# A change to a kernel

A Trainium2 kernel in raw Bass. Each change is traced through the code before it is run; then its result is given, and at the end why.

## The inputs

From the reference program:

~~~python
D_MODEL = 1024
BATCH = 1
SEQ = 512
DEPTH = 2
N_META = 16
ROPE_THETA = 500000.0
EPS = 1e-6
Q_BLOCK = 128
CHUNK = 128
NEG = -1e30
MLA_HEADS = 8
MLA_NOPE = 64
MLA_ROPE = 32
MLA_QK = MLA_NOPE + MLA_ROPE
MLA_V = 64
MLA_Q_RANK = 384
MLA_KV_RANK = 256
SSD_HEADS = 8
SSD_HEAD_DIM = 64
SSD_INNER = SSD_HEADS * SSD_HEAD_DIM
SSD_GROUPS = 2
SSD_STATE = 64
SSD_CONV = 5
SSD_CONV_CH = SSD_INNER + 2 * SSD_GROUPS * SSD_STATE
DIFF_HEADS = 4
DIFF_QK = 64
DIFF_V = 2 * DIFF_QK
DIFF_ROPE = DIFF_QK // 4
MLSTM_HEADS = 4
MLSTM_QK = 64
MLSTM_V = 128
D_MIX = MLA_HEADS * MLA_V + SSD_INNER + DIFF_HEADS * DIFF_V + MLSTM_HEADS * MLSTM_V
D_FF = -(-8 * D_MODEL // (3 * 256)) * 256
IN_COLS = sum(IN_SPLITS)
kernel_name = 'hybrid_mla_ssd_diff_mlstm_encoder'
~~~

The reference program's inputs, by name, type and shape:

~~~text
x: float32 [1, 512, 1024]
meta_tokens: float32 [16, 1024]
attn_norm_g: float32 [2, 1024]
w_in: float32 [2, 1024, 5056]
mla_q_norm_g: float32 [2, 384]
mla_kv_norm_g: float32 [2, 256]
mla_w_uq: float32 [2, 384, 768]
mla_w_ukv: float32 [2, 256, 1024]
mla_q_head_g: float32 [2, 96]
mla_k_head_g: float32 [2, 96]
mla_out_g: float32 [2, 512]
ssd_conv_w: float32 [2, 5, 768]
ssd_conv_b: float32 [2, 768]
ssd_dt_bias: float32 [2, 2, 8]
ssd_a_log: float32 [2, 2, 8]
ssd_d: float32 [2, 8]
ssd_norm_g: float32 [2, 512]
diff_q_head_g: float32 [2, 64]
diff_k_head_g: float32 [2, 64]
diff_lambda: float32 [2, 4, 64]
diff_out_g: float32 [2, 128]
mlstm_i_bias: float32 [2, 2, 4]
mlstm_f_bias: float32 [2, 2, 4]
mlstm_out_g: float32 [2, 128]
w_out: float32 [2, 2048, 1024]
ffn_norm_g: float32 [2, 1024]
w_ffn_in: float32 [2, 1024, 5632]
w_ffn_out: float32 [2, 2816, 1024]
~~~

## The kernel

This version passes the check below. Parts that the changes do not touch are left out, as marked.

~~~python
from contextlib import ExitStack
import numpy as np
import concourse.bass as bass
from concourse import mybir
FP32 = mybir.dt.float32
FP32R = mybir.dt.float32r
ALU = mybir.AluOpType
ACT = mybir.ActivationFunctionType
AX = mybir.AxisListType
DEPTH, D_MODEL, N_META, SEQ = 2, 1024, 16, 512
EPS, NEG = 1e-6, -1e30
P = 128
T = N_META + SEQ
HALF = T // 2
KD = D_MODEL // P
TILES = [(i * P, min(P, T - i * P)) for i in range(-(-T // P))]
NT = len(TILES)
WIDE = NT * P
MLA_H, MLA_NOPE, MLA_ROPE, MLA_V = 8, 64, 32, 64
MLA_QK = MLA_NOPE + MLA_ROPE
Q_RANK, KV_RANK = 384, 256
SSD_H, SSD_P, SSD_G, SSD_N, TAPS = 8, 64, 2, 64, 5
DIFF_H, DIFF_QK, DIFF_V, DIFF_ROPE = 4, 64, 128, 16
ML_H, ML_QK, ML_V = 4, 64, 128
# ... lines 25 to 27 left out
XS, BM, CM, MISC, ZT, MO, DQ, DK, MQ, MK, MV, CQ, CKV, DV = 0, 4, 5, 6, 7, 11, 15, 19, 23, 25, 27, 31, 34, 36
N_IN = 40
G_SSD, G_ML = 15, 31
SLOT = KD * P
# ... lines 32 to 35 left out
RAW = 2
PARTS = 2
N_RAW = N_SLOT + 1
UQ_HEADS = 3
# ... lines 40 to 46 stand in the diff
C_ML, C_DT, C_NM = 2 * SSD_H, NDEC, NDEC + 2 * SSD_H
NCOL = C_NM + 2 * ML_H
def layout(fields):
    at, out = 0, {}
# ... lines 51 to 57 left out
PARAM, N_PARAM = layout([("attn_g", KD), ("ffn_g", KD), ("q_g", 3), ("kv_g", 2), ("qh_g", 1), ("kh_g", 1), ("mla_out_g", 4),
                         ("conv_w", 6 * TAPS), ("conv_b", 6), ("ssd_g", 4), ("ssd_d", SSD_H), ("dq_g", 1), ("dk_g", 1),
                         ("diff_out_g", 1), ("ml_out_g", 1), ("bias", 1), ("a_log", 1), ("i_bias", 1), ("lam", 4 * DIFF_QK),
                         ("lambda_init", 2)])
# ... lines 62 to 69 stand in the diff
TR_X, TR_OS, TR_MV, TR_OM, TR_DV, TR_OA, TR_OD = range(0, 7 * NT, NT)
class Signal:
    def __init__(self, sem, per):
        self.sem, self.per = sem, per
    def at(self, layer, k):
        return layer * self.per + k
def trunk(nc, x_t, w_stream, w_heads, params, consts, out):
    ctx = ExitStack()
    with ctx:
# ... lines 79 to 82 left out
        def signal(name, per):
            return Signal(ctx.enter_context(nc.semaphore(name)), per)
        h = sb("h", [P, KD, T])
        proj_at = nc.sbuf_base
        proj = sb("proj", [P, N_IN * T])
        proj_r = overlaid("proj_r", [P, N_IN * T], FP32R, proj_at)
        mix = sb("mix", [P, KM * T], FP32R)
        raw = sb("raw", [P, RAW, SLOT])
# ... lines 91 to 97 left out
        sq = sb("sq", [P, 2, T])
        rstd = sb("rstd", [P, T])
        rstd2 = sb("rstd2", [P, T])
# ... lines 101 to 119 left out
        eps = sb("eps", [P, 1])
# ... lines 121 to 124 left out
        def C(name, rows_=slice(0, P)):
            return con[rows_, CONST[name][0]:CONST[name][1]]
        def par_at(layer, name, i=0, n=1, rows_=slice(0, P)):
            a = PARAM[name][0] + i
            return par[rows_, layer, a:a + n]
        def tile_of(buf, k, a=0, b=T, rows_=slice(0, P)):
            return buf[rows_, k * T + a:k * T + b]
        def halves(ap):
            return ap.rearrange("p (a b) -> p a b", b=HALF)
        def pair(p, rows_=slice(0, P)):
            return pb[rows_, 2 * p:2 * p + 2, 0:HALF]
# ... lines 136 to 143 left out
        o_ml = o_dif = o_tok
        v_mla = v_dif = x_tok
        def cb(g, j, a, b, rows_):
            if j == NT - 1:
                return (qh[rows_, 1, a:b], kh[rows_, 1, a:b])[g]
            return tile_of(proj, (XS, DV)[g] + j, a, b, rows_)
# ... lines 150 to 172 left out
        def att(n):
# ... lines 174 to 179 left out
            return (tile_of(proj, DQ + hd // 2, i * P, (i + 1) * P, r), tile_of(proj, DK + hd // 2, rows_=r),
                    lambda j: v_dif[0:TILES[j][1], j, (hd // 2) * DIFF_V:(hd // 2 + 1) * DIFF_V], DIFF_V, DIFF_QK ** -0.5, i, hd)
        def prepare(prep, n, stages=range(6)):
            hd, i = n // NT, n % NT
# ... lines 184 to 189 stand in the diff
                return 2
            if G_ML <= g < G_OUT2:
# ... lines 192 to 208 left out
        mixed = signal("mixed", KM)
# ... lines 210 to 215 stand in the diff
        rs_used = signal("rs_used", 8 + 1 + 2 + 2 * MLA_H)
# ... lines 217 to 220 left out
        o_sig = signal("o_sig", 4)
# ... lines 222 to 234 left out
        cb_ready = signal("cb_ready", 2 * NT)
# ... lines 236 to 248 left out
        v_ready = signal("v_ready", NT)
# ... lines 250 to 269 left out
        def _(sp):
# ... lines 271 to 294 left out
        def _(pool):
# ... lines 296 to 307 left out
            for l in range(DEPTH):
                for s in range(N_SLOT):
# ... lines 310 to 315 left out
                    if s == N_IN - 1:
                        pool.wait_ge(w_used.sem, w_used.at(l, N_IN))
                        pool.wait_ge(rs_used.sem, rs_used.at(l, 9))
                        pool.wait_ge(tr_evac.sem, tr_evac.at(l, TR_OM + NT))
                        for k in range(KD):
                            lead, other = mixed_parts(k)
                            nc.gpsimd.tensor_copy(lead, tile_of(proj, MIXED[k])).then_inc(mixed_lead.sem, 1)
# ... lines 323 to 326 left out
                    if 0 <= t < 8:
                        pool.wait_ge(rs_used.sem, rs_used.at(l, t + 1))
                        pool.wait_ge(rot_ready.sem, rot_ready.at(l, t + 1))
                        nc.gpsimd.tensor_tensor(tile_of(proj, DQ + t), tile_of(proj, DQ + t), C("cos_d"),
                                                ALU.mult).then_inc(qcos.sem, 1)
        @block.tensor
        def _(pe):
            def product(p, lhs_t, rhs, start, stop, rows_=slice(0, P)):
                for a in range(2):
# ... lines 336 to 345 stand in the diff
                for k in range(k0, k1):
                    s = g + k // KD if g < G_FOUT else S_FOUT + 3 * (g - G_FOUT) + k // KD
# ... lines 348 to 359 left out
            def dense(l, g, operand):
                pe.wait_ge(evac.sem, evac.at(l, max(g - 2, 0)))
# ... lines 362 to 366 left out
            def row_bcast(l, u, p):
                pe.wait_ge(e_raw.sem, e_raw.at(l, u * NT))
                r = C("rowsel")[:, unit(u)[2]:unit(u)[2] + 1].to_broadcast([P, P])
                product(p, r, rows, True, True).then_inc(rowb.sem, 1)
# ... lines 371 to 381 left out
            def to_features(buf):
                def one(b, f, i):
                    w = TILES[i][1]
                    return nc.tensor.transpose(pb[:, b, f * P:f * P + w], buf[0:w, i, f * P:(f + 1) * P],
                                               C("ident")[0:w, 0:w])
                return one
            pe.wait_ge(const_in.sem, 16)
# ... lines 389 to 395 stand in the diff
                            pe.wait_ge(xg_ready.sem, xg_ready.at(l, k + 1))
                            pe.wait_ge(evac.sem, evac.at(l, 0))
# ... lines 398 to 400 left out
                pe.wait_ge(evac.sem, evac.at(l, G_SSD))
# ... lines 402 to 411 left out
                row_bcast(l, 0, 0)
                for g in range(SSD_G):
# ... lines 414 to 421 stand in the diff
                for u in range(2 * SSD_H):
                    hd, d, _ = unit(u)
                    if d == 0:
                        pe.wait_ge(y_evac.sem, y_evac.at(l, max(hd - 1, 0)))
                    for j, (_, kw) in enumerate(TILES):
# ... lines 427 to 440 left out
                        if j == 0 and 0 <= u - 4 < 8:
                            pe.wait_ge(rs_ready.sem, rs_ready.at(l, RS_D + min(u - 2, 8)))
                            pe.wait_ge(rs_used.sem, rs_used.at(l, u - 3))
                            product(1, C("perm_d"), tile_of(proj, DQ + u - 4), True, True).then_inc(rot_ready.sem, 1)
                        if j == 2 and 0 <= u - 2 < 8:
                            pe.wait_ge(rot_used.sem, rot_used.at(l, max(u - 3, 0)))
                            norm_sum(l, SQ_D + u - 2, 1, 1, ones="ones_h")
                pe.wait_ge(y_evac.sem, y_evac.at(l, SSD_H))
# ... lines 449 to 454 stand in the diff
                def qk(n):
                    u, j = 2 * SSD_H + n // NT, n % NT
                    hd, d, _ = unit(u)
                    a, w = TILES[j]
                    lo, hi = rng(d, j)
                    r = slice(64 * (hd % 2), 64 * (hd % 2) + 64)
                    k_t = tile_of(proj, MK + hd // 2, a, a + w, r)
                    q_t = tile_of(proj, MQ + hd // 2, rows_=r)
                    if hi - lo == T:
# ... lines 464 to 470 stand in the diff
                pe.wait_ge(rs_ready.sem, rs_ready.at(l, RS_S + 1))
                pe.wait_ge(roped.sem, roped.at(l, 8))
                for n in range(STEPS_ML):
                    v, j = n // NT, n % NT
                    hd, d, _ = unit(2 * SSD_H + v)
                    pe.wait_ge(m_ready.sem, m_ready.at(l, STEPS_SSD + n + 1))
# ... lines 477 to 482 left out
                    for i in (range(j, NT) if d == 0 else range(j + 1)):
                        first = (j == 0 and i in (0, 3)) if d == 0 else (i, j) in ((0, 0), (3, 3))
                        c = (i % 3) * (ML_V + 1)
                        last = nc.tensor.matmul(pb[:, 4 + i // 3, c:c + ML_V + 1],
                                                mbuf[0:kw, (STEPS_SSD + n) % 2, i * P - lo:i * P - lo + P],
                                                v_ml[0:kw, j, hd, :], start=first, stop=(j == NT - 1), skip_group_check=True)
                    last.then_inc(m_used.sem, 1)
                    if j == NT - 2 and v + 1 < 2 * ML_H:
                        row_bcast(l, 2 * SSD_H + v + 1, 0)
                    if v in JOB_UNITS and j == 0:
                        pe.wait_ge(evac.sem, evac.at(l, G_ML + v))
                        norm_sum(l, *JOB_UNITS[v][0:2], 3)
                    if v in JOB_UNITS and j == 2:
                        pe.wait_ge(rs_ready.sem, rs_ready.at(l, JOB_UNITS[v][2] + 1))
                    beside(l, G_ML + v, j, xg_parts, LATE_CHUNKS if v in JOB_UNITS else CHUNKS_ML)
                for j in range(NT):
# ... lines 499 to 514 stand in the diff
                    rws = slice(0, MLA_QK)
                    if what == 0:
                        pe.wait_ge(rot_used.sem, rot_used.at(l, 8 + e))
                        pe.wait_ge(rs_ready.sem, rs_ready.at(l, RS_M + e))
                        c_w = 0 if side else 1 + hd // UQ_HEADS
                        pe.wait_ge(head_in[c_w].sem, 16 * (l + 1))
                        if side == 0:
                            w, m, n, t0 = w_head[:, c_w, :], MLA_QK, 3, CQ
                            o = (hd % UQ_HEADS) * 3 * MLA_QK
                        else:
                            w, m, n, t0 = w_head[:, c_w, :], MLA_NOPE, 2, CKV
                            o = hd * 2 * MLA_NOPE
                        for c in range(n):
                            last = product(3, w[:, o + c * m:o + (c + 1) * m], tile_of(proj, t0 + c), c == 0, c == n - 1,
                                           slice(0, m))
                        last.then_inc(p_ps.sem, 1)
                    elif what == 1:
                        pe.wait_ge(p_copy.sem, p_copy.at(l, e + 1))
                        norm_sum(l, SQ_M + e, 1, 3, rws)
                    else:
                        pe.wait_ge(rs_used.sem, rs_used.at(l, 11 + e + 1))
                        product(3, C("perm_m", rws)[:, 0:MLA_QK], (qh, kh)[side][rws, hd % 2, 0:T], True, True,
                                rws).then_inc(rot_ready.sem, 1)
                def scores(n):
                    q, k, _, _, _, i, hd = att(n)
# ... lines 540 to 542 left out
                    product(n % 2, q, k, True, True).then_inc(s_ps.sem, 1)
                def turn(n):
# ... lines 545 to 548 left out
                    nc.tensor.transpose(pb[0:w, TAIL_O, 0:P], ebuf[:, n % 2, a:a + w], C("ident")).then_inc(tail_ps.sem, 1)
# ... lines 550 to 553 left out
                def values(n):
                    _, _, v, dv, _, _, _ = att(n)
                    pe.wait_ge(pt_main.sem, pt_main.at(l, n + 1))
                    pe.wait_ge(pt_tail.sem, pt_tail.at(l, min(n + 2, N_ATT_M if n < N_ATT_M else N_ATT)))
                    pe.wait_ge(o_evac.sem, o_evac.at(l, n))
                    for j, (_, w) in enumerate(TILES):
# ... lines 560 to 571 stand in the diff
                    hd, i = n // NT, n % NT
                    if n + 1 < N_ATT_M:
# ... lines 574 to 605 left out
                pe.wait_ge(evac.sem, evac.at(l, G_OUT2))
                for k in range(KD):
                    pe.wait_ge(mixed.sem, mixed.at(l, KD + k + 1))
# ... lines 609 to 621 stand in the diff
                    if k == 0:
                        pe.wait_ge(evac.sem, evac.at(l, G_FOUT - 2))
                    pe.wait_ge(act_ready.sem, act_ready.at(l, k + 1))
# ... lines 625 to 634 stand in the diff
            def link(ins):
                chained[0] += 1
                ins.then_inc(act_chain.sem, 1)
                act.wait_ge(act_chain.sem, chained[0])
# ... lines 639 to 644 stand in the diff
                nc.scalar.activation(dst[rows_, :], dst[rows_, :], ACT.Exp, scale=-0.5).then_inc(rs_ready.sem, 1)
            def exps(l, n):
                u, j = n // NT, n % NT
                lo, hi = rng(unit(u)[1], j)
                e = ebuf[0:TILES[j][1], n % 2, 0:hi - lo]
                act.wait_ge(e_raw.sem, e_raw.at(l, n + 1))
                nc.scalar.activation(e, e, ACT.Exp).then_inc(e_exp.sem, 1)
            def out_squares(l, base, buf, width_rows=None):
                for i in range(NT):
                    if i >= 2:
                        act.wait_ge(ored.sem, ored.at(l, base + i - 1))
                    nc.scalar.activation(ebuf[:, i % 2, 0:512], buf[:, i, :], ACT.Square).then_inc(osq.sem, 1)
            def out_rstd(l, which, groups):
                act.wait_ge(ored.sem, ored.at(l, (which + 1) * NT))
                link(nc.scalar.activation(hs[:, 0:groups * NT], hs[:, 0:groups * NT], ACT.Ln, scale=groups / 512.0, bias=eps[:, :]))
                nc.scalar.activation(hs[:, 0:groups * NT], hs[:, 0:groups * NT], ACT.Exp, scale=-0.5).then_inc(orstd.sem, 1)
            def softmax(l, n):
                scale = att(n)[4]
# ... lines 663 to 671 left out
            def lead(l, s):
# ... lines 673 to 675 left out
                n, r = l * N_SLOT + s, l * N_RAW + s + (s >= N_IN)
                act.wait_ge(loaded[r % RAW].sem, 16 * (r // RAW + 1))
                if n >= PARTS:
                    act.wait_ge(w_used.sem, n - PARTS + 1)
# ... lines 680 to 688 stand in the diff
                if l == 0:
# ... lines 690 to 699 stand in the diff
                        lead(l, g + 1)
                    if 0 <= g - 2 < 6:
                        f = g - 2
                        act.wait_ge(conv_ready.sem, conv_ready.at(l, f + 1))
                        nc.scalar.activation(tile_of(proj, f), kh[:, f % 2, :], ACT.Silu).then_inc(conv_act.sem, 1)
                    if g == ZT + 1:
# ... lines 706 to 711 left out
                        nc.scalar.activation(ebuf[d24, 1, :], ebuf[d24, 1, :], ACT.Ln, bias=1.0).then_inc(dec_ln.sem, 1)
                        act.wait_ge(lam_sum.sem, lam_sum.at(l, 1))
                        nc.scalar.activation(lam_e[:, :], lam_s[:, :], ACT.Exp).then_inc(lam_exp.sem, 1)
                        nc.scalar.preload_act_table_set("silu_and_others")
                    if g > MISC + 1:
                        act.wait_ge(evac.sem, evac.at(l, g))
# ... lines 718 to 720 left out
                        else:
                            nc.scalar.activation(t, t, ACT.Tanh, scale=0.5).then_inc(o_tanh.sem, 1)
                nc.scalar.preload_act_table_set("natural_log_exp_and_others")
                for n in range(STEPS_SSD):
# ... lines 725 to 728 left out
                    if j == 2 and 0 <= u - 1 < 8:
                        act.wait_ge(evac.sem, evac.at(l, DQ + u))
                        square(l, SQ_D + u - 1, halves(tile_of(proj, DQ + u - 1)))
                    if j == NT - 1 and 0 <= u - 2 < 8:
                        act.wait_ge(rs_used.sem, rs_used.at(l, u - 2))
                        rsqrt(l, SQ_D + u - 1, 1, DIFF_QK, rstd2)
                act.wait_ge(cols_ready.sem, cols_ready.at(l, 1))
                nc.scalar.activation(enm[:, :, :], cols[:, :, C_NM:NCOL], ACT.Exp).then_inc(enm_ready.sem, 1)
# ... lines 737 to 742 stand in the diff
                    act.wait_ge(evac.sem, evac.at(l, g + 1))
# ... lines 744 to 750 stand in the diff
                    if (v, j) in ((5, 2), (5, 3)):
                        tile_square(3 + j - 2, CKV + j - 2)
                    if (v, j) == (4, 1):
                        act.wait_ge(rs_used.sem, rs_used.at(l, 9))
                        rsqrt(l, SQ_C + 3, 3, Q_RANK, rstd2)
                    if (v, j) == (6, 1):
                        act.wait_ge(rs_used.sem, rs_used.at(l, 10))
                        rsqrt(l, SQ_C + 5, 3, KV_RANK, rstd2)
                    if j == 1:
                        lead(l, G_ML + v + 1)
                act.wait_ge(nd_evac.sem, nd_evac.at(l, 2 * ML_H))
                out_squares(l, 0, o_ml)
                out_rstd(l, 0, ML_H)
                rws = slice(0, MLA_QK)
                def prep(stage, hd):
                    side, what = stage // 3, stage % 3
                    e = 2 * hd + side
                    if what == 0:
                        act.wait_ge(p_copy.sem, p_copy.at(l, e + 1))
                        act.wait_ge(sq_used.sem, sq_used.at(l, SQ_M + e - 1))
                        nc.scalar.activation(sq[rws, (SQ_M + e) % 2, :], (qh, kh)[side][rws, hd % 2, 0:T],
                                             ACT.Square).then_inc(sq_ready.sem, 1)
                    elif what == 1:
                        act.wait_ge(rs_used.sem, rs_used.at(l, 11 + e))
                        rsqrt(l, SQ_M + e + 1, 3, MLA_QK, rstd2, rws)
# ... lines 776 to 801 left out
                out_squares(l, 2 * NT, o_dif)
# ... lines 803 to 810 stand in the diff
                    act.wait_ge(evac.sem, evac.at(l, G_FIN + 2 * j + 1))
                    nc.scalar.activation(ebuf[:, j % 2, :], ebuf[:, j % 2, :], ACT.Silu).then_inc(gsilu.sem, 1)
                    lead(l, S_FIN + 2 * j + 3)
                if l + 1 < DEPTH:
                    nc.scalar.preload_act_table_set("natural_log_exp_and_others")
                for s in range(S_FOUT + 2, N_SLOT + 2):
# ... lines 817 to 823 stand in the diff
            def link(ins):
                chained[0] += 1
                ins.then_inc(dve_chain.sem, 1)
                dve.wait_ge(dve_chain.sem, chained[0])
            def gains(l, k, name, dst):
                lead, rest = dst(k)
                g = par_at(l, name, k)
# ... lines 831 to 836 stand in the diff
                nc.vector.tensor_tensor(rest, tile_of(proj, MIXED[k]), lead.bitcast(FP32), ALU.subtract).then_inc(mixed.sem, 1)
            def scale_out(l, g, dst):
                dve.wait_ge(w_used.sem, w_used.at(l, slot_end(g)))
                nc.vector.tensor_tensor(halves(dst), pair(bank_pair(g)), halves(rstd[:, :]), ALU.mult).then_inc(evac.sem, 1)
            def residual(l, g, k):
                dve.wait_ge(w_used.sem, w_used.at(l, slot_end(g)))
                nc.vector.tensor_tensor(halves(h[:, k, :]), halves(h[:, k, :]), pair(bank_pair(g)), ALU.add).then_inc(evac.sem, 1)
            def conv(l, f):
# ... lines 845 to 850 left out
                for s in shifts:
                    a, b = max(0, -s), T - max(0, s)
                    ins = nc.vector.scalar_tensor_tensor(out=acc[:, a:b], in0=src[:, a + s:b + s],
# ... lines 854 to 859 left out
            def normed(l, src, gain, rows_=slice(0, P), count=True):
                ins = nc.vector.scalar_tensor_tensor(out=src, in0=src, scalar=gain, in1=rstd2[rows_, :], op0=ALU.mult, op1=ALU.mult)
                return ins.then_inc(rs_used.sem, 1) if count else ins
# ... lines 863 to 873 left out
            def exponents(l, n):
                u, j = n // NT, n % NT
                _, d, r = unit(u)
                lo, hi = rng(d, j)
                w = TILES[j][1]
                rw = slice(0, w)
                if j == 0:
                    dve.wait_ge(rowb.sem, rowb.at(l, u + 1))
                dve.wait_ge(m_ready.sem, m_ready.at(l, max(n - 1, 0)))
                e = ebuf[rw, n % 2, :]
                m = mask(d, j)
                runs = [(lo, hi)] if hi <= HALF or lo >= HALF else [(lo, HALF), (HALF, hi)]
                if (lo, hi) == (0, T):
                    ins = nc.vector.scalar_tensor_tensor(out=halves(e[:, 0:T]), in0=pair(0, rw), scalar=cols[rw, j, r:r + 1],
                                                         in1=halves(m), op0=ALU.add, op1=ALU.min)
                else:
                    for a, b in runs:
                        ins = nc.vector.scalar_tensor_tensor(out=e[:, a - lo:b - lo],
                                                             in0=pb[rw, a // HALF, a % HALF:a % HALF + b - a],
                                                             scalar=cols[rw, j, r:r + 1], in1=m[:, a - lo:b - lo],
                                                             op0=ALU.add, op1=ALU.min)
                ins.then_inc(e_raw.sem, 1)
# ... lines 896 to 917 left out
            def ml_unit(l, v):
                hd, d, _ = unit(2 * SSD_H + v)
# ... lines 920 to 926 left out
                for i in range(NT):
                    num = pb[:, b + i // 3, (i % 3) * (ML_V + 1):(i % 3) * (ML_V + 1) + ML_V]
                    o = o_ml[:, i, hd * ML_V:(hd + 1) * ML_V]
                    if d == 0:
                        ins = nc.vector.tensor_scalar(o, num, den2[:, i:i + 1], None, ALU.mult)
                    else:
                        ins = nc.vector.scalar_tensor_tensor(out=o, in0=num, scalar=den2[:, i:i + 1], in1=o, op0=ALU.mult, op1=ALU.add)
# ... lines 934 to 940 left out
            def out_scales(l, which, groups, buf):
                dve.wait_ge(orstd.sem, orstd.at(l, which + 1))
                for i in range(NT):
                    o = buf[:, i, :].rearrange("p (g v) -> p g v", g=groups)
                    if groups == 1:
                        nc.vector.tensor_scalar(buf[:, i, :], buf[:, i, :], hs[:, i:i + 1], None, ALU.mult).then_inc(oscaled.sem, 1)
                    else:
                        nc.vector.tensor_tensor(o, o, hs[:, i * groups:(i + 1) * groups].unsqueeze(2).to_broadcast([P, groups, 512 // groups]),
                                                ALU.mult).then_inc(oscaled.sem, 1)
            def row_max(l, n):
                scale = att(n)[4]
# ... lines 952 to 961 left out
            def att_out(l, n):
                _, _, _, dv, _, i, hd = att(n)
# ... lines 964 to 970 left out
                else:
                    o = o_dif[:, i, (hd // 2) * dv:(hd // 2 + 1) * dv]
                    if hd % 2 == 0:
                        dve.wait_ge(o_ps.sem, o_ps.at(l, n + 1))
                        nc.vector.tensor_scalar(o, src, r, None, ALU.mult).then_inc(o_evac.sem, 1)
                    else:
# ... lines 977 to 979 left out
                        nc.vector.scalar_tensor_tensor(out=o, in0=src, scalar=r, in1=o, op0=ALU.mult, op1=ALU.add).then_inc(o_evac.sem, 1)
            nc.vector.memset(eps[:, :], EPS).then_inc(eps_ready.sem, 1)
            dve.wait_ge(par_in.sem, 16)
            dve.wait_ge(cleared.sem, 5)
            for l in range(DEPTH):
                if l:
                    dve.wait_ge(w_used.sem, w_used.at(l, 0))
                for k in range(KD):
                    if l == 0:
                        dve.wait_ge(x_in[k].sem, 16)
# ... lines 990 to 995 stand in the diff
                    scale_out(l, g, tile_of(proj, g))
                    if g < 6:
                        dve.wait_ge(evac.sem, evac.at(l, g + 1))
                        conv(l, g)
                    if g == MISC:
                        dve.wait_ge(table_in.sem, 16)
                        dve.wait_ge(evac.sem, evac.at(l, MISC + 1))
                        nc.vector.tensor_scalar(ebuf[d24, 0, :], tile_of(proj, MISC, rows_=d24), par_at(l, "bias", rows_=d24),
                                                C("sign", d24), ALU.add, ALU.mult).then_inc(dec_u.sem, 1)
# ... lines 1005 to 1007 left out
                    if g == MISC + 3:
# ... lines 1009 to 1028 left out
                        link(nc.vector.tensor_tensor(gain_d[:, :], par_at(l, "diff_out_g"), par_at(l, "lambda_init", 1), ALU.mult))
                dve.wait_ge(cols_ps.sem, cols_ps.at(l, 1))
                nc.vector.tensor_copy(cols[:, 0:NT - 1, :], pb[:, 7, 0:(NT - 1) * NCOL].rearrange("p (i c) -> p i c", c=NCOL))
                nc.vector.tensor_copy(cols[0:TILES[-1][1], NT - 1, :], pb[0:TILES[-1][1], 7, (NT - 1) * NCOL:NT * NCOL]).then_inc(cols_ready.sem, 1)
# ... lines 1033 to 1051 stand in the diff
                    if j == 0 and 0 <= u - 3 < 8:
                        t = u - 3
                        dve.wait_ge(rs_ready.sem, rs_ready.at(l, RS_D + t + 1))
                        normed(l, tile_of(proj, DQ + t), par_at(l, "dq_g" if t < 4 else "dk_g"))
                    if j == 1 and 0 <= u - 4 < 8:
                        t = u - 4
                        dve.wait_ge(rot_ready.sem, rot_ready.at(l, t + 1))
                        nc.vector.tensor_tensor(halves(sines), pair(1), halves(C("sin_d")), ALU.mult).then_inc(rot_used.sem, 1)
                    if j == 2 and 0 <= u - 4 < 8:
# ... lines 1061 to 1063 left out
                        nc.vector.tensor_tensor(tile_of(proj, DQ + t), tile_of(proj, DQ + t), sines, ALU.add).then_inc(roped.sem, 1)
# ... lines 1065 to 1067 left out
                dve.wait_ge(m_ready.sem, m_ready.at(l, STEPS_SSD))
                for i in range(NT):
                    def gated(dst, src):
                        return nc.vector.tensor_tensor(dst, src, dst, ALU.mult)
                    from_transposes(l, TR_OS + i, feature_block(proj, ZT, i), i, True, gated)
                nc.vector.memset(v_ml[:, :, :, ML_V], 1.0)
                for i in range(NT):
# ... lines 1075 to 1085 stand in the diff
                    if n + 1 < STEPS:
# ... lines 1087 to 1098 stand in the diff
                            normed(l, tile_of(proj, t0 + c), par_at(l, gain, c), count=(c == tiles - 1))
                ml_unit(l, 2 * ML_H - 1)
# ... lines 1101 to 1110 stand in the diff
                    e = 2 * hd + side
                    buf = (qh, kh)[side]
                    if what == 0:
                        dve.wait_ge(s_ps.sem, s_ps.at(l, max(hd - 1, 0) * NT))
                        dve.wait_ge(p_ps.sem, p_ps.at(l, e + 1))
                        if side == 1:
                            nc.vector.tensor_copy(buf[kr, hd % 2, 0:T], tile_of(proj, MISC, rows_=kr))
                        m = slice(0, MLA_QK if side == 0 else MLA_NOPE)
                        nc.vector.tensor_copy(halves(buf[m, hd % 2, 0:T]), pair(3, m)).then_inc(p_copy.sem, 1)
                        dve.wait_ge(p_copy.sem, p_copy.at(l, e + 1))
                    elif what == 1:
                        dve.wait_ge(rs_ready.sem, rs_ready.at(l, RS_M + e + 1))
                        normed(l, buf[rws, hd % 2, 0:T], par_at(l, ("qh_g", "kh_g")[side], rows_=rws), rws)
                    else:
                        dve.wait_ge(rot_ready.sem, rot_ready.at(l, 8 + e + 1))
                        t0, src = rstd[kr, :], buf[kr, hd % 2, 0:T]
# ... lines 1127 to 1140 stand in the diff
                    if n + 1 < N_ATT_M:
                        row_max(l, n + 1)
# ... lines 1143 to 1181 left out
                for k in range(KD):
# ... lines 1183 to 1188 stand in the diff
                        dve.wait_ge(act_ready.sem, act_ready.at(l, j - 1))
# ... lines 1190 to 1192 left out
                    dve.wait_ge(evac.sem, evac.at(l, G_FIN + 2 * j + 2))
                    prod = ebuf[:, j % 2, :]
                    link(nc.vector.tensor_tensor(prod, prod, mbuf[:, j % 2, 0:T], ALU.mult))
                    lead, rest = act_parts(j)
                    link(nc.vector.tensor_copy(lead, prod))
# ... lines 1198 to 1203 stand in the diff
    dk, dv, mq, mk, mv, mo, mi, mf = 2480, 2992, 3504, 3760, 4016, 4528, 5040, 5048
# ... lines 1205 to 1209 left out
def _weights(w_in, w_uq, w_ukv, w_out, w_fi, w_fo):
# ... lines 1211 to 1215 left out
    order = np.r_[4:8, 12:16, 0:4, 8:12]
    for l in range(DEPTH):
        wi = np.concatenate([w_in[l], np.zeros((D_MODEL, 1), f)], 1)[:, cols]
        tiles = lambda w, kt: w.reshape(kt, P, -1, P).transpose(2, 1, 0, 3)
# ... lines 1220 to 1224 left out
        for hd in range(MLA_H):
# ... lines 1226 to 1240 left out
    def put(name, v, rows_=P):
# ... lines 1242 to 1254 left out
    put("ssd_g", lambda l: tiled(a["ssd_norm_g"][l], 4))
# ... lines 1256 to 1332 left out
~~~

## The check

Each version is built for the chip and then run in the instruction-level simulator with its race detector on. The run must end, and the outputs must be finite and agree with the reference within bounds. A version can fail by a data race, a semaphore race, a deadlock, NaN or inf, wrong values, a read of memory that it has not written, or a refusal by the build. The simulator fills memory that was never written with NaN and refuses most reads of bytes that still belong to an earlier tile.

## Change 1, to the kernel above

~~~diff
--- before.py
+++ after.py
@@ -40,7 +40,7 @@
 G_OUT1, G_OUT2, G_FIN, G_FOUT = N_IN, N_IN + KD, N_IN + 2 * KD, N_IN + 2 * KD + 2 * KF
 N_GROUP = G_FOUT + KD
 CHUNKS_SSD = ((0, 0), (0, 2), (2, 4), (4, 6), (6, 8))
-CHUNKS_ML = ((0, 0), (0, 2), (2, 4), (4, 5), (5, 8))
+CHUNKS_ML = ((0, 0), (0, 1), (1, 3), (3, 4), (4, 8))
 CHUNKS_DIFF = ((0, 2), (2, 4), (4, 6), (6, 7), (7, 8))
 LATE_CHUNKS = ((0, 0), (0, 0), (0, 3), (3, 6), (6, 8))
 NDEC = 2 * SSD_H + 2 * ML_H
@@ -62,8 +62,8 @@
 STEPS_SSD, STEPS_ML, STEPS = 2 * SSD_H * NT, 2 * ML_H * NT, 2 * (SSD_H + ML_H) * NT
 N_ATT_M = MLA_H * NT
 N_ATT = N_ATT_M + 2 * DIFF_H * NT
-SQ_A, SQ_D, SQ_S, SQ_C, SQ_M, SQ_F = 0, KD, KD + 8, KD + 12, KD + 17, KD + 17 + 2 * MLA_H
-N_SQ = SQ_F + KD
+SQ_D, SQ_S, SQ_C, SQ_M = 0, 8, 12, 17
+N_SQ = SQ_M + 2 * MLA_H
 RS_A, RS_D, RS_S, RS_C, RS_M, RS_F = 0, 1, 9, 10, 12, 12 + 2 * MLA_H
 N_RS = RS_F + 1
 JOB_UNITS = {4: (SQ_C, 3, RS_C), 6: (SQ_C + 3, 2, RS_C + 1)}
@@ -184,6 +184,15 @@
             stage, ahead = ((2, 1), (4, 1), (5, 1), (0, 2), (1, 2))[i]
             if hd + ahead < MLA_H and stage in stages:
                 prep(stage, hd + ahead)
+        def opening(value, turned_out, prep):
+            order = [value, value, prep, value, prep, value, prep, value, prep, turned_out, turned_out, prep,
+                     turned_out, turned_out, prep, turned_out, prep, prep]
+            for k, step in enumerate(order):
+                c = order[:k].count(step)
+                if step == prep:
+                    step(c % 6, c // 6)
+                else:
+                    step(c)
         TURN, TAIL_O = 4, 5
         def bank_pair(g):
             if G_SSD <= g < G_ML:
@@ -210,6 +219,9 @@
         w_used = signal("w_used", N_SLOT)
         evac = signal("evac", N_GROUP)
         xg_ready = signal("xg_ready", 2 * KD)
+        res_sq = signal("res_sq", 2 * KD)
+        added = signal("added", 2 * KD)
+        res_sum = signal("res_sum", 2)
         sq_ready = signal("sq_ready", N_SQ)
         sq_used = signal("sq_used", N_SQ)
         rs_ready = signal("rs_ready", N_RS)
@@ -336,10 +348,13 @@
                     last = nc.tensor.matmul(pb[rows_, 2 * p + a, 0:HALF], lhs_t, rhs[:, a * HALF:(a + 1) * HALF],
                                             start=start, stop=stop)
                 return last
-            def norm_sum(l, s0, n, p, rows_=slice(0, P), stops=True, starts=True, ones="ones"):
+            def norm_sum(l, s0, n, p, rows_=slice(0, P), ones="ones"):
                 for k in range(n):
                     pe.wait_ge(sq_ready.sem, sq_ready.at(l, s0 + k + 1))
-                    product(p, C(ones, rows_), sq[rows_, (s0 + k) % 2, :], starts and k == 0, stops and k == n - 1).then_inc(sq_used.sem, 1)
+                    product(p, C(ones, rows_), sq[rows_, (s0 + k) % 2, :], k == 0, k == n - 1).then_inc(sq_used.sem, 1)
+            def residual_sum(l, count):
+                pe.wait_ge(added.sem, added.at(l, count * KD))
+                product(0, C("ones"), rstd2, True, True).then_inc(res_sum.sem, 1)
             def split_product(l, g, k0, k1, operand):
                 p = bank_pair(g)
                 k_all = KF if g >= G_FOUT else KD
@@ -389,7 +404,7 @@
             pe.wait_ge(cleared.sem, 5)
             for l in range(DEPTH):
                 if l == 0:
-                    norm_sum(l, SQ_A, KD, 0)
+                    residual_sum(0, 1)
                 for g in range(G_SSD):
                     if g == 0:
                         for k in range(KD):
@@ -414,8 +429,8 @@
                     r = slice(64 * g, 64 * g + 64)
                     for j, (a, w) in enumerate(TILES):
                         pe.wait_ge(tr_evac.sem, tr_evac.at(l, TR_X + NT))
-                        pe.wait_ge(cb_ready.sem, cb_ready.at(l, g * NT + j))
-                        product(2, tile_of(proj, BM, a, a + w, r), tile_of(proj, CM, rows_=r), True, True,
+                        pe.wait_ge(cb_ready.sem, cb_ready.at(l, max(g * NT + j - 1, 0)))
+                        product(1 + (g * NT + j) % 2, tile_of(proj, BM, a, a + w, r), tile_of(proj, CM, rows_=r), True, True,
                                 slice(0, w)).then_inc(cb_ps.sem, 1)
                 pe.wait_ge(cols_ready.sem, cols_ready.at(l, 1))
                 pe.wait_ge(cb_ready.sem, cb_ready.at(l, 2 * NT))
@@ -449,6 +464,7 @@
                 pe.wait_ge(evac.sem, evac.at(l, G_ML))
                 for i in range(NT):
                     out_transposes(l, TR_OS + i, to_features(o_tok), i)
+                row_bcast(l, 2 * SSD_H, 0)
                 for i in range(NT):
                     out_transposes(l, TR_MV + i, to_tokens(MV), i)
                 norm_sum(l, SQ_S, 4, 3)
@@ -464,7 +480,6 @@
                         product(1, k_t, q_t, True, True, slice(0, w)).then_inc(qk_ps.sem, 1)
                     else:
                         nc.tensor.matmul(pb[0:w, 2, 0:hi - lo], k_t, q_t[:, lo:hi], start=True, stop=True).then_inc(qk_ps.sem, 1)
-                row_bcast(l, 2 * SSD_H, 0)
                 pe.wait_ge(roped.sem, roped.at(l, 8))
                 qk(0)
                 pe.wait_ge(tr_evac.sem, tr_evac.at(l, TR_MV + NT))
@@ -499,16 +514,16 @@
                     beside(l, N_IN - 1, j, xg_parts, CHUNKS_DIFF)
                 n_uv = l * N_RAW + N_IN
                 pe.wait_ge(loaded[n_uv % RAW].sem, 16 * (n_uv // RAW + 1))
-                w = raw[:, n_uv % RAW, :]
+                w_uv = raw[:, n_uv % RAW, :]
                 pe.wait_ge(nd_evac.sem, nd_evac.at(l, 2 * ML_H))
                 pe.wait_ge(rs_used.sem, rs_used.at(l, 11))
-                for i, (a, wd) in enumerate(TILES):
+                def v_product(i):
+                    a, wd = TILES[i]
                     pe.wait_ge(v_ready.sem, v_ready.at(l, max(i - 1, 0)))
                     for c in range(2):
                         last = nc.tensor.matmul(pb[0:wd, 4 + i % 2, 0:512], tile_of(proj, CKV + c, a, a + wd),
-                                                w[:, c * 512:(c + 1) * 512], start=(c == 0), stop=(c == 1))
+                                                w_uv[:, c * 512:(c + 1) * 512], start=(c == 0), stop=(c == 1))
                     last.then_inc(v_ps.sem, 1)
-                pe.wait_ge(evac.sem, evac.at(l, N_IN))
                 def prep(stage, hd):
                     side, what = stage // 3, stage % 3
                     e = 2 * hd + side
@@ -560,12 +575,14 @@
                         last = nc.tensor.matmul(pb[:, TAIL_O, P:P + dv], mbuf[0:w, n % 2, j * P:(j + 1) * P],
                                                 v(j), start=(j == 0), stop=(j == NT - 1))
                     last.then_inc(o_ps.sem, 1)
-                pe.wait_ge(v_ready.sem, v_ready.at(l, NT))
-                for i in range(NT):
+                def mlstm_turned(i):
+                    pe.wait_ge(v_ready.sem, v_ready.at(l, NT))
                     pe.wait_ge(oscaled.sem, oscaled.at(l, i + 1))
                     out_transposes(l, TR_OM + i, to_features(o_ml), i)
-                for s in range(8):
-                    prep(s % 6, s // 6)
+                def first_prep(stage, hd):
+                    pe.wait_ge(evac.sem, evac.at(l, N_IN))
+                    prep(stage, hd)
+                opening(v_product, mlstm_turned, first_prep)
                 pe.wait_ge(tr_evac.sem, tr_evac.at(l, TR_OM + NT))
                 scores(0)
                 for n in range(N_ATT_M):
@@ -609,13 +626,12 @@
                     split_product(l, G_OUT2, k, k + 1, lambda k: mixed_parts(KD + k))
                 for g in range(1, KD):
                     dense(l, G_OUT2 + g, lambda k: mixed_parts(KD + k))
-                    norm_sum(l, SQ_F + g - 1, 1, 0, starts=(g == 1), stops=False)
                 for k in range(KD):
                     pe.wait_ge(xg_ready.sem, xg_ready.at(l, KD + k + 1))
                     if k == 0:
                         pe.wait_ge(evac.sem, evac.at(l, G_FIN - 2))
                     split_product(l, G_FIN, k, k + 1, ffn_parts)
-                norm_sum(l, SQ_F + KD - 1, 1, 0, starts=False)
+                residual_sum(l, 2)
                 for g in range(1, 2 * KF):
                     dense(l, G_FIN + g, ffn_parts)
                 for k in range(KF):
@@ -625,10 +641,8 @@
                     split_product(l, G_FOUT, k, k + 1, act_parts)
                 for g in range(1, KD):
                     dense(l, G_FOUT + g, act_parts)
-                    if l + 1 < DEPTH:
-                        norm_sum(l + 1, SQ_A + g - 1, 1, 0, starts=(g == 1), stops=False)
                 if l + 1 < DEPTH:
-                    norm_sum(l + 1, SQ_A + KD - 1, 1, 0, starts=False)
+                    residual_sum(l + 1, 1)
         @block.scalar
         def _(act):
             chained = [0]
@@ -639,6 +653,14 @@
             def square(l, s, src, rows_=slice(0, P)):
                 act.wait_ge(sq_used.sem, sq_used.at(l, max(s - 1, 0)))
                 nc.scalar.activation(halves(sq[rows_, s % 2, :]), src, ACT.Square).then_inc(sq_ready.sem, 1)
+            def residual_square(l, s, k):
+                n = KD * s + k
+                act.wait_ge(added.sem, added.at(l, max(n - 1, 0)))
+                nc.scalar.activation(halves(sq[:, k % 2, :]), halves(h[:, k, :]), ACT.Square).then_inc(res_sq.sem, 1)
+            def residual_rstd(l, s):
+                act.wait_ge(res_sum.sem, res_sum.at(l, s + 1))
+                link(nc.scalar.activation(halves(rstd[:, :]), pair(0), ACT.Ln, scale=1.0 / D_MODEL, bias=eps[:, :]))
+                nc.scalar.activation(rstd[:, :], rstd[:, :], ACT.Exp, scale=-0.5).then_inc(rs_ready.sem, 1)
             def rsqrt(l, s, p, n, dst, rows_=slice(0, P)):
                 act.wait_ge(sq_used.sem, sq_used.at(l, s))
                 link(nc.scalar.activation(halves(dst[rows_, :]), pair(p, rows_), ACT.Ln, scale=1.0 / n, bias=eps[rows_, :]))
@@ -680,9 +702,6 @@
                 if s == N_IN:
                     act.wait_ge(p_ps.sem, p_ps.at(l, 2 * MLA_H))
                 nc.scalar.activation(parts[:, n % PARTS, 0, :], raw[:, r % RAW, :], ACT.Copy).then_inc(lead_ready.sem, 1)
-            def residual_square(l, s0, k, ready):
-                act.wait_ge(evac.sem, ready)
-                square(l, s0 + k, halves(h[:, k, :]))
             act.wait_ge(par_in.sem, 16)
             act.wait_ge(eps_ready.sem, 1)
             for l in range(DEPTH):
@@ -690,10 +709,10 @@
                     nc.scalar.preload_act_table_set("natural_log_exp_and_others")
                     for k in range(KD):
                         act.wait_ge(x_in[k].sem, 16)
-                        square(l, SQ_A + k, halves(h[:, k, :]))
+                        residual_square(l, 0, k)
                     lead(l, 0)
                     lead(l, 1)
-                rsqrt(l, SQ_A + KD, 0, D_MODEL, rstd)
+                residual_rstd(l, 0)
                 nc.scalar.preload_act_table_set("silu_and_others")
                 for g in range(1, G_SSD + 1):
                     if g < G_SSD:
@@ -737,6 +756,7 @@
                 act.wait_ge(tr_evac.sem, tr_evac.at(l, TR_OS + NT))
                 for f in range(4):
                     square(l, SQ_S + f, halves(tile_of(proj, ZT + f)))
+                exps(l, STEPS_SSD)
                 act.wait_ge(rs_used.sem, rs_used.at(l, 8))
                 rsqrt(l, SQ_S + 4, 3, 512, rstd2)
                 def tile_square(s, g):
@@ -744,7 +764,8 @@
                     square(l, SQ_C + s, halves(tile_of(proj, g)))
                 for n in range(STEPS_SSD, STEPS):
                     v, j = (n - STEPS_SSD) // NT, n % NT
-                    exps(l, n)
+                    if n > STEPS_SSD:
+                        exps(l, n)
                     if (v, j) in ((3, 2), (3, 3), (4, 0)):
                         s = (v - 3) * 2 + max(j - 2, 0)
                         tile_square(s, CQ + s)
@@ -803,8 +824,9 @@
                 out_rstd(l, 2, DIFF_H)
                 for k in range(KD):
                     lead(l, S_OUT2 + k + 2)
-                    residual_square(l, SQ_F, k, evac.at(l, G_OUT2 + k + 1))
-                rsqrt(l, SQ_F + KD, 0, D_MODEL, rstd)
+                    act.wait_ge(evac.sem, evac.at(l, G_OUT2 + k + 1))
+                    residual_square(l, 1, k)
+                residual_rstd(l, 1)
                 nc.scalar.preload_act_table_set("silu_and_others")
                 for j in range(KF):
                     lead(l, S_FIN + 2 * j + 2)
@@ -817,7 +839,8 @@
                     lead(l, s)
                     k = s - S_FOUT - 4
                     if k >= 0 and k % 3 == 0 and l + 1 < DEPTH:
-                        residual_square(l + 1, SQ_A, k // 3, evac.at(l, G_FOUT + k // 3 + 1))
+                        act.wait_ge(evac.sem, evac.at(l, G_FOUT + k // 3 + 1))
+                        residual_square(l + 1, 0, k // 3)
         @block.vector
         def _(dve):
             chained = [0]
@@ -831,6 +854,14 @@
                 link(nc.vector.tensor_scalar(lead, h[:, k, :], g, None, ALU.mult))
                 nc.vector.scalar_tensor_tensor(out=rest, in0=h[:, k, :], scalar=g, in1=lead.bitcast(FP32), op0=ALU.mult,
                                                op1=ALU.subtract).then_inc(xg_ready.sem, 1)
+            def add_square(l, s, k):
+                n = KD * s + k
+                dve.wait_ge(res_sq.sem, res_sq.at(l, n + 1))
+                if k:
+                    dve.wait_ge(added.sem, added.at(l, n))
+                    nc.vector.tensor_tensor(rstd2[:, :], rstd2[:, :], sq[:, k % 2, :], ALU.add).then_inc(added.sem, 1)
+                else:
+                    nc.vector.tensor_copy(rstd2[:, :], sq[:, 0, :]).then_inc(added.sem, 1)
             def mixed_split(l, k):
                 lead, rest = mixed_parts(k)
                 link(nc.vector.tensor_copy(lead, tile_of(proj, MIXED[k])))
@@ -990,6 +1021,8 @@
                     else:
                         dve.wait_ge(evac.sem, evac.at(l - 1, G_FOUT + k + 1))
                     gains(l, k, "attn_g", xg_parts)
+                    if l == 0:
+                        add_square(l, 0, k)
                 dve.wait_ge(rs_ready.sem, rs_ready.at(l, RS_A + 1))
                 d24 = slice(0, NDEC)
                 for g in range(G_SSD):
@@ -1033,19 +1066,19 @@
                 dve.wait_ge(cols_ready.sem, cols_ready.at(l, 1))
                 for i in range(NT):
                     from_transposes(l, TR_X + i, x_tok[0:TILES[i][1], i, :], i, op=copy)
+                exponents(l, 0)
                 for g in range(SSD_G):
                     for j, (_, w) in enumerate(TILES):
                         dve.wait_ge(cb_ps.sem, cb_ps.at(l, g * NT + j + 1))
-                        nc.vector.tensor_copy(halves(cb(g, j, 0, T, slice(0, w))), pair(2, slice(0, w))).then_inc(cb_ready.sem, 1)
+                        nc.vector.tensor_copy(halves(cb(g, j, 0, T, slice(0, w))), pair(1 + (g * NT + j) % 2, slice(0, w))).then_inc(cb_ready.sem, 1)
                 dve.wait_ge(cb_ready.sem, cb_ready.at(l, 2 * NT))
-                exponents(l, 0)
                 sines = kh[:, 0, :]
                 for n in range(STEPS_SSD):
                     u, j = n // NT, n % NT
                     if n + 1 < STEPS_SSD:
                         exponents(l, n + 1)
                     weights(l, n)
-                    if j == 0 and u >= 1:
+                    if j == 1 and u >= 1:
                         scale_out(l, DQ + u - 1, tile_of(proj, DQ + u - 1))
                     if j == 2 and u % 2 == 0 and u:
                         ssd_head(l, u // 2 - 1)
@@ -1075,11 +1108,6 @@
                     def by_head(dst, src):
                         return nc.vector.tensor_copy(dst, src.rearrange("p (h v) -> p h v", v=ML_V))
                     from_transposes(l, TR_MV + i, v_ml[0:TILES[i][1], i, :, 0:ML_V], i, op=by_head)
-                dve.wait_ge(rs_ready.sem, rs_ready.at(l, RS_S + 1))
-                for f in range(4):
-                    ins = nc.vector.scalar_tensor_tensor(out=tile_of(proj, ZT + f), in0=tile_of(proj, ZT + f), scalar=par_at(l, "ssd_g", f),
-                                                         in1=rstd2[:, :], op0=ALU.mult, op1=ALU.mult)
-                ins.then_inc(rs_used.sem, 1)
                 dve.wait_ge(enm_ready.sem, enm_ready.at(l, 1))
                 exponents(l, STEPS_SSD)
                 for n in range(STEPS_SSD, STEPS):
@@ -1087,12 +1115,16 @@
                         exponents(l, n + 1)
                     weights(l, n)
                     v, j = (n - STEPS_SSD) // NT, n % NT
+                    if n == STEPS_SSD:
+                        dve.wait_ge(rs_ready.sem, rs_ready.at(l, RS_S + 1))
+                        for f in range(4):
+                            normed(l, tile_of(proj, ZT + f), par_at(l, "ssd_g", f), count=(f == 3))
                     if j == NT - 1 and v < 2 * ML_H - 1:
                         ml_unit(l, v)
-                    if j == 0 and v >= 1:
+                    if j == 1 and v >= 1:
                         scale_out(l, G_ML + v - 1, tile_of(proj, G_ML + v - 1))
-                    if v in JOB_UNITS and j == NT - 1:
-                        s0, tiles, norm = JOB_UNITS[v]
+                    if v - 1 in JOB_UNITS and j == 1:
+                        s0, tiles, norm = JOB_UNITS[v - 1]
                         dve.wait_ge(rs_ready.sem, rs_ready.at(l, norm + 1))
                         t0, gain = (CQ, "q_g") if norm == RS_C else (CKV, "kv_g")
                         for c in range(tiles):
@@ -1101,10 +1133,10 @@
                 scale_out(l, N_IN - 2, tile_of(proj, N_IN - 2))
                 out_sums(l, 0, ML_H)
                 scale_out(l, N_IN - 1, tile_of(proj, N_IN - 1))
-                for i, (_, w) in enumerate(TILES):
+                def value(i):
+                    w = TILES[i][1]
                     dve.wait_ge(v_ps.sem, v_ps.at(l, i + 1))
                     nc.vector.tensor_copy(v_mla[0:w, i, :], pb[0:w, 4 + i % 2, :]).then_inc(v_ready.sem, 1)
-                out_scales(l, 0, ML_H, o_ml)
                 rws, kr = slice(0, MLA_QK), slice(MLA_NOPE, MLA_QK)
                 def prep(stage, hd):
                     side, what = stage // 3, stage % 3
@@ -1127,14 +1159,18 @@
                         nc.vector.tensor_tensor(halves(t0), pair(3, kr), halves(C("sin_m", kr)), ALU.mult).then_inc(rot_used.sem, 1)
                         link(nc.vector.tensor_tensor(src, src, C("cos_m", kr), ALU.mult))
                         nc.vector.tensor_tensor(src, src, t0, ALU.add).then_inc(roped.sem, 1)
-                dve.wait_ge(o_sig.sem, o_sig.at(l, 4))
-                for i in range(NT):
+                def mlstm_turned(i):
                     def gate(dst, src):
                         return nc.vector.scalar_tensor_tensor(out=dst, in0=src, scalar=par_at(l, "ml_out_g"), in1=dst,
                                                               op0=ALU.mult, op1=ALU.mult)
+                    if i == 0:
+                        dve.wait_ge(o_sig.sem, o_sig.at(l, 4))
                     from_transposes(l, TR_OM + i, feature_block(proj, MO, i), i, True, gate)
-                for s in range(8):
-                    prep(s % 6, s // 6)
+                def value_and_scales(i):
+                    value(i)
+                    if i == 1:
+                        out_scales(l, 0, ML_H, o_ml)
+                opening(value_and_scales, mlstm_turned, prep)
                 row_max(l, 0)
                 for n in range(N_ATT_M):
                     hd, i = n // NT, n % NT
@@ -1183,6 +1219,7 @@
                     residual(l, G_OUT2 + k, k)
                     dve.wait_ge(evac.sem, evac.at(l, G_OUT2 + k + 1))
                     gains(l, k, "ffn_g", ffn_parts)
+                    add_square(l, 1, k)
                 dve.wait_ge(rs_ready.sem, rs_ready.at(l, RS_F + 1))
                 for j in range(KF):
                     if j >= 2:
@@ -1198,6 +1235,10 @@
                     nc.vector.tensor_tensor(rest, prod, lead.bitcast(FP32), ALU.subtract).then_inc(act_ready.sem, 1)
                 for k in range(KD):
                     residual(l, G_FOUT + k, k)
+                    if l + 1 < DEPTH and k:
+                        add_square(l + 1, 0, k - 1)
+                if l + 1 < DEPTH:
+                    add_square(l + 1, 0, KD - 1)
 def _columns():
     cq, ckv, kr, z = 0, 384, 640, 672
     xbc, dt, dq = 1184, 1952, 1968
~~~

### Trace

1. Hunks in order.
- CHUNKS_ML: k ranges of the side products.
- SQ_A and SQ_F dropped: SQ_D=0, SQ_S=8, SQ_C=12, SQ_M=17, N_SQ=33.
- `opening`: interleaves value products, MO transposes and preps.
- New semaphores res_sq, added, res_sum.
- PE `residual_sum`: pair 0, reads rstd2.
- cb products alternate pairs 1 and 2.
- `row_bcast(l, 2 * SSD_H, 0)` moves ahead of the MV transposes.
- `v_product`, `mlstm_turned` and `first_prep` replace straight loops.
- Residual norm_sum calls in the OUT2, FIN and FOUT phases go.
- ACT: `residual_square`, `residual_rstd`; `exps(l, STEPS_SSD)` earlier.
- DVE: `add_square` accumulates in rstd2; `exponents(l, 0)` earlier; `scale_out` at j == 1; ssd_g scaling inside step 80; job scaling one unit later; the opening.

2. Sq counts. PE norm_sum runs 8 (D) + 4 (S) + 3 + 2 (C) + 16 (M) = 33 = N_SQ. `square` s waits for sq_used ≥ s-1, so the user of slot s-2 is done. The last s, 32, uses slot 0, as does s=0 of the next layer. That one waits for at(l+1, 0), all 33, so it is covered.

3. Residual sq slots. `n = KD * s + k`, wait `added.at(l, max(n - 1, 0))`. At k=2, added ≥ 1 means slot 0 was read by DVE. At s=1, k=0 (n=8), added ≥ 7 frees slot 0; PE's last norm_sum read of it was waited for by ACT in `rsqrt(l, SQ_M + e + 1...)`. At l+1, k=0 waits for 16(l+1), all done. DVE waits for res_sq ≥ n+1. Each s adds 8, so 16 = per.

4. Does rstd2 lose live data? The k=0 `tensor_copy` at s=1 follows DVE's last `normed`; PE's s=0 read precedes res_sum, then ACT, then `rs_ready RS_A + 1`, which DVE waits for. At s=0 of l+1, PE's s=1 read is ordered by `RS_F + 1`. For k≥1, `added.at(l, n)` closes the same-engine read-after-write, which a DRAIN alone would not, as the VectorE page of the Trainium skill states. ACT's next write to rstd2 follows its wait for res_sum.

5. PE side. `product(0, C("ones"), rstd2, ...)` slices an fp32 SBUF tensor, legal. Calls: (0,1), (l,2), (l+1,1); waits added ≥ 8, 16, 24; res_sum reaches 1, 2, 3, and ACT waits for at(l, s+1). Pair 0 was already held for this sum from OUT2 group 1 on, so writing it later meets no dense group. `start=True` on one matmul per bank clears and overwrites.

6. Deadlock in FOUT? DVE runs residual(k), then add_square(l+1, 0, k-1). ACT squares k-1 after `lead` of slot S_FOUT+4+3(k-1), which needs slot S_FOUT+2+3(k-1) used: the last slot of group k-1, already consumed. The last square: s = S_FOUT+25 gives k=21, 21//3 = 7, inside the range. OUT2: square k follows the lead of S_OUT2+k+2, which needs slot S_OUT2+k used, and evac k+1, which DVE has posted. No cycle. h is rewritten only after DVE has waited for res_sq of its reader.

7. cb products. Index m = g*NT+j, pair 1+m%2, wait cb_ready ≥ m-1: copy m-2, the last reader of that pair, is done. DVE reads the same pair. Pair 1 is free of dense outputs by `evac.at(l, G_SSD)`, and PE waits for all 10 before the SSD loop. The copies overwrite XS, DV, qh and kh, never BM or CM.

8. `exponents(l, 0)` before the copies: rowb 1 comes from `row_bcast(l, 0, 0)`, issued ahead of the cb products; cols_ready was waited for. It reads pair 0 while PE writes 1 or 2, so no bank is shared.

9. row_bcast(16) before the MV transposes: do these write pair 0? The address lines are left out. Before the change, norm_sum in pair 3, row_bcast in pair 0 and qk(0) in pair 1 all came before the wait `TR_MV + NT`, so a transpose bank there would already have raced; banks 4 and 5 remain. Its own wait is e_raw ≥ 80, the last reader of the old rows.

10. Step 80. DVE: exponents 80, 81, weights(80), wait RS_S+1. ACT: four squares, exps(80), then rsqrt. PE: MV transposes, norm_sum, qk(0), then its wait for RS_S+1. exps(80) needs e_raw 81, which needs only the MV transposes, enm and rowb. weights(80) needs exps(80) and qk(0). rsqrt needs the norm_sum. All advance. rs_used goes to 9 once, by `count=(f == 3)`.

11. scale_out at j == 1. Group u of the SSD phase shares pair 2 with group u-1, and PE's first chunk is at j=1. Previously m_ready of (u,1) implied the evacuation; now scale_out follows weights. Does `beside` wait for evac itself? Its lines are left out. But `beside(l, N_IN - 1, j, ..., CHUNKS_DIFF)` starts at j=0 in a loop with no m_ready wait beside it, which suggests that the helper carries its own evac wait. With that wait PE stalls after its matmul of step (u,0) or (u,1); DVE's weights(u,1) needs only m_used through (u-1,4), so it arrives.

12. ML jobs. At (4,0) PE waits for evac G_ML+4, now posted at DVE (4,1). weights(4,1) needs qk(n+1); its issue lines are left out, between the m_ready wait and the matmul. With qk issued there, no cycle. ACT (4,1) rsqrt needs rs_used 9; (6,1) needs 10, posted by DVE at (5,1); (7,1) posts 11. `(5, 3)` needs evac 36, posted at (5,1). The chunks (0,1),(1,3),(3,4),(4,8) cover 8.

13. Opening. The order holds 5 values, 5 turned, 8 preps, identical on PE and DVE. v_product(i) waits v_ready i-1, freeing bank 4+i%2. Preps use pair 3 after `evac.at(l, N_IN)`. Transposes wait for all 5 v_ready. out_scales after value 1 needs orstd, whose ACT work needs only out_sums, issued earlier. ACT's prep order is unchanged, and p_copy counts match. The old code let preps write pair 3 with OM transposes unevacuated, so those banks differ. Pool's wait for TR_OM+NT comes later but feeds no printed prep.

14. Weighing. No fault stands in the printed lines. The riskiest new access is PE's first chunk of a side product after the evacuation moved to j == 1; the DIFF call argues that `beside` waits for evac. The rstd2 accumulation is closed by `dve.wait_ge(added.sem, added.at(l, n))`. The forecast is a pass, with doubt left on the unseen helpers.

Verdict before the run: it passes the check (chance of passing: 83 in 100).

### Result

The version deadlocked.

~~~text
DeadlockException: Deadlock detected!
simulate(): machine quiescent with 11 timeline(s) still parked — deadlock:
  Core 0: ACT waits for PE, PE waits for DVE, DVE waits for ACT.
  Core 0: ACT is stuck at I-19688 (Activation, kernel.py:655): sq_used (Sem130) is 12 and must be >= 13. PE I-3714 (Matmult, kernel.py:348) would add 1, but comes 2 instructions after I-3712, where PE is stuck; 53 more instructions would add to it.
  Core 0: PE is stuck at I-3712 (EventSemaphore, just before kernel.py:348): evac (Sem124) is 34 and must be >= 35. DVE I-23421 (TensorTensor, kernel.py:871) would add 1, but comes 2 instructions after I-23418, where DVE is stuck; 181 more instructions would add to it.
  Core 0: DVE is stuck at I-23418 (EventSemaphore, just before kernel.py:941): e_exp (Sem154) is 101 and must be >= 102. ACT I-19690 (Activation, kernel.py:673) would add 1, but comes 1 instruction after I-19688, where ACT is stuck; 138 more instructions would add to it.
  Core 0: SP is stuck at I-141 (DMACopy, kernel.py:297): split (Sem120) i
~~~

## Trying a fix

ACT has issued `exps` for step 100, unit (4, 0), and now squares `CQ + 2` as s = 14: `sq_used` must reach 13. The first matmul of PE's `norm_sum` for `JOB_UNITS[4]` would supply it, but PE first waits for `evac` 35. DVE posts 35 in `scale_out(l, G_ML + 3, ...)`, which `if j == 1 and v >= 1` moved behind `weights` of step 101. That step needs `e_exp` 102, which ACT issues only after the square. This closes the cycle; the SP line is cut. Either the evacuation must precede step 101's exponential, or the square must follow it. Moving the square to (4, 1) keeps the later evacuation. `JOB_UNITS[6]` has no such slip: its squares at (5, 2) and (5, 3) need only unit 4's sums.

~~~diff
--- before.py
+++ after.py
@@ -767,5 +767,5 @@
                     if n > STEPS_SSD:
                         exps(l, n)
-                    if (v, j) in ((3, 2), (3, 3), (4, 0)):
+                    if (v, j) in ((3, 2), (3, 3), (4, 1)):
                         s = (v - 3) * 2 + max(j - 2, 0)
                         tile_square(s, CQ + s)
~~~

At (4, 1) ACT issues `exps` before the square, so DVE can pass `weights(4, 1)` and post `evac` 35. The index stays 2 * 1 + 0 = 2, and the square still precedes the `rsqrt` of that step. PE waits for `rs_ready` only at (4, 2), so the norm can finish. Step 101's score product likely precedes PE's wait, though its issue line is left out. The main risk is a race or stall in the later opening or residual sums, which this run never reached. Chance of passing: 77 in 100.

The patched version passed the check.

The pass confirms that the square at `(4, 1)` breaks the cycle; the patched version was not run on a chip. It cures the fault and gives up only the square's earlier place. Two claims need correcting: `product` signals on `last`, its second matmul; the squares at `(5, 2)` and `(5, 3)` also wait for `evac.at(l, g + 1)`, 35 and 36, both posted by (5, 1). No other printed place needs mending.

## Why change 1 failed

A post may move behind another call only if nothing which that call needs waits, through any engine, for the post. The rule comes from the code: each engine meets its waits in its own program order. Before the change, `scale_out` under `j == 0` came before the next trip's `weights`, so it needed no exponentials beyond those of its own trip. The Trainium skill's page on hangs lists an unsatisfiable set of semaphore waits as a cause, so a chip would hang too (not run).

The trace in hindsight. Step 12 went wrong. It found the right place, "At (4,0) PE waits for evac G_ML+4, now posted at DVE (4,1)", but then tested only qk for `weights(4,1)` and ended with "With qk issued there, no cycle". The other input, the exponentials of (4,1), was never followed, although step 10 had named exps as a need of weights(80).

The printed ACT loop showed the square of `(4, 0)` between the two calls of `exps`, and the printed `square` showed its wait for a sum that stands behind PE's evac wait.

Step 2 checked `square` only for slot reuse, not for whether the release could arrive. Step 11 left out the same input: it said that `weights(u,1)` "needs only m_used through (u-1,4)", while the report shows DVE in that call's place at (4, 1) waiting for `e_exp`. Step 14 wrote "No fault stands in the printed lines", which was false of the place of the square, ranked the `beside` evac wait as the main risk and passed over this one. The rs_used counts of 9 to 11 in step 12 and the opening's 5, 5 and 8 in step 13 hold.

To carry over. When a signal's post is moved behind another call, list every input of that call and follow each to its engine's queue, checking whether a wait ahead of it there needs the post, directly or through other engines.
